# A change to a kernel

A Trainium2 kernel in raw Bass. Each change is traced through the code before it is run; then its result is given, and at the end why.

## The inputs

From the reference program:

~~~python
D_MODEL = 1024
BATCH = 1
SEQ = 1024
DEPTH = 1
HEAD_DIM = 64
ATT_GROUPS = ((128, 1), (512, 4), (2048, 16))
HEADS_PER_GROUP = 4
N_ATT_HEADS = HEADS_PER_GROUP * len(ATT_GROUPS)
ATT_WIDTH = N_ATT_HEADS * HEAD_DIM
ATT_MERGED = HEADS_PER_GROUP * HEAD_DIM
BLK = 128
POOL_WINDOWS = (2, 4, 8, 16)
POOL_GROUP_WIDTH = 3 * D_MODEL // 16
POOL_WIDTH = POOL_GROUP_WIDTH * len(POOL_WINDOWS)
D_FF = 4 * D_MODEL
N_IN = 3 * ATT_WIDTH + POOL_WIDTH + 2 * D_MODEL
NORM_EPS = 1e-6
ALIBI_MAX_BIAS = 8.0
GRID_W = 64
N_ATT_HEADS_2 = 8
ATT_HEAD_DIM = 64
D_ATT = N_ATT_HEADS_2 * ATT_HEAD_DIM
WIN_H_MAX = 8
WIN_W = 16
Q_BLOCK_W = 16
KV_BLOCK_W = Q_BLOCK_W + WIN_W
N_COL_BLOCKS = GRID_W // Q_BLOCK_W
D_REC = D_MODEL
N_REC_BLOCKS = 16
REC_BLOCK = D_REC // N_REC_BLOCKS
CONV_W = 4
LRU_C = 8.0
N_DIR = 2
D_FF_2 = 4 * D_MODEL
EPS = 1e-6
D_IN = 3 * D_ATT + 2 * D_REC + 2 * D_MODEL
SPLITS = [int(v) for v in np.cumsum([D_ATT, D_ATT, D_ATT, D_REC, D_REC, D_MODEL])]
def setup_inputs(seed=0):
    out = dict(first_inputs(seed))
    for name, value in second_inputs(seed + 1).items():
        if name != "x":
            out[name + "_2"] = value
    return out
def setup_inputs(seed=0):
    import zlib
    import numpy as np
    out = dict(_drawn_inputs(seed))
    spreads = {}
    factors = {'norm_mix_g': 4.162, 'norm_mlp_g': 3.072, 'rpb_2': 64.0, 'b_rg_a_2': 8.0, 'b_rg_i_2': 8.0}
    for name, (base, spread) in spreads.items():
        noise = np.random.default_rng([zlib.crc32(name.encode()), seed]).standard_normal(out[name].shape)
        drawn = base * np.exp(spread * noise) if base else spread * noise
        out[name] = __import__('jax').numpy.asarray(drawn.astype(out[name].dtype))
    for name, factor in factors.items():
        out[name] = (out[name] * factor).astype(out[name].dtype)
    return out
~~~

## The kernel

This version passes the check below. Parts that the changes do not touch are left out, as marked.

~~~python
from contextlib import ExitStack
import numpy as np
import concourse.bass as bass
from concourse import mybir
F32 = mybir.dt.float32
FR = mybir.dt.float32r
ALU = mybir.AluOpType
ACT = mybir.ActivationFunctionType
AXX = mybir.AxisListType.X
P = 128
S = 1024
D = 1024
# ... lines 13 to 16 left out
N_PAIR1 = 6
# ... lines 18 to 47 left out
EXTRA = 4
U_OUT = 8
U_ATT2, U_GAT0, U_GATT, U_REC, U_MRG2 = 3 * N_PAIR2 + EXTRA + 1, 3, 6, 25, 15
SPREADS = (1, 2, 3)
NORM_ORDER = [(k, c) for c in range(2) for k in (4, 5, 6, 7, 2, 3, 0, 1)]
EARLY = 4
NPAIR = 16
NKT = 16
A11, A12, A21, A22 = range(4)
H11, H21, H22, H12, HT = 0, 1, 2, 3, 4
B11, T1, B21, B22, T3, T2, T4 = range(7)
DRAM_BLOCK = {B11: 0, B21: 1, B22: 2, T1: 3, T2: 4, T3: 5, T4: 6}
FF_STEPS = ((A22, T4, 0, True), (A11, B11, 1, True), (A21, T3, 0, False),
            (A11, T2, 1, False), (A22, T1, 0, True), (A12, B21, 1, True))
LAST_R = 2
class Stage:
    def __init__(self, u, t, a, d):
        self.u, self.t, self.a, self.d = u, t, a, d
STAGES = {}
_u = _t = _a = _d = 0
for _name, _nu, _na, _nd in (
        ("att1", N_GATE, 1, 0), ("mrg1", 12, 0, 0), ("out1", U_OUT, 0, 8),
        ("att2", U_ATT2, U_ATT2, 0), ("gat0", U_GAT0, 0, 5), ("gatt", U_GATT, 3, 3),
        ("rec", U_REC, 49, 0), ("mrg2", U_MRG2, 7, 8), ("out2", U_OUT, 0, 8)):
    STAGES[_name] = Stage(_u, _t, _a, _d)
    _t += {"att1": N_GATE, "mrg1": 22}.get(_name, _na + _nd)
    _u, _a, _d = _u + _nu, _a + _na, _d + _nd
N_UNITS = _u
U_MIX, U_AO, T_MIX, T_AO = (16, 17), (24, 25), 16, 28
U_PO = [18 + n if n < 6 else 20 + n for n in range(KT)]
# ... lines 78 to 84 stand in the diff
        base = (nc.sbuf_base + 31) // 32 * 32
        A0 = base
        B0 = A0 + 64 * KB
        G0 = B0 + 64 * KB
        W0 = G0 + 32 * KB
        Z0 = W0 + 24 * KB
        T0 = Z0 + 8 * KB + 256
        C0 = T0 + 16 * KB + 64
        def at(name, shape, off, dt=F32):
            return nc.alloc_sbuf_tensor_at(name, shape, dt, offset=off)
        a_hi = at("a_hi", [P, KT, S], A0, FR)
        a_lo = at("a_lo", [P, KT, S], A0 + 32 * KB, FR)
        b_hi = at("b_hi", [P, KT, S], B0, FR)
        b_lo = at("b_lo", [P, KT, S], B0 + 32 * KB, FR)
        res = at("res", [P, KT, S], G0)
        zt = at("zt", [P, 2, S], Z0)
        w_raw = at("w_raw", [P, 2, S], W0)
        w_hi = at("w_hi", [P, 2, S], W0 + 8 * KB, FR)
        w_lo = at("w_lo", [P, 2, S], W0 + 16 * KB, FR)
        sq = at("sq", [P, 2, S], T0)
        sqsum = at("sqsum", [P, S], T0 + 8 * KB)
        diag = at("diag", [P, KT, P], T0 + 12 * KB)
        sqsum_g = at("sqsum_g", [P, S], Z0)
        sqh = at("sqh", [P, 4, HC], T0)
        e_diag = at("e_diag", [P, 2, 4, P], Z0 + 4 * KB)
        ntmp = at("ntmp", [P, 2 * KT - EARLY, HC], B0)
        og = at("og", [P, N_PAIR1, S], B0)
        qkv1 = at("qkv1", [P, 2, 3, S], B0 + 24 * KB)
        vtok1 = at("vtok1", [P, 2, 8, P], B0 + 48 * KB)
        qk1l = at("qk1l", [P, 2, 3, S], B0 + 24 * KB, FR)
        qk1h_at = ((B0 + 56 * KB, B0 + 60 * KB), (G0 + 16 * KB, G0 + 20 * KB))
        qk1h = [[at(f"qk1h{p}{n}", [P, S], o_at, FR) for n, o_at in enumerate(
            qk1h_at[p % 2] if p < 5 else (B0 + 24 * KB, B0 + 36 * KB))] for p in range(N_PAIR1)]
# ... lines 118 to 292 left out
        sems = {}
        def sem(name):
            if name not in sems:
                sems[name] = ctx.enter_context(nc.semaphore(name))
            return sems[name]
        s_w = [sem("s_w0"), sem("s_w1")]
        s_whi, s_wlo = sem("s_whi"), sem("s_wlo")
        s_mm, s_outA, s_outD = sem("s_mm"), sem("s_outA"), sem("s_outD")
        def V(name, i=0, n=1):
            return vec[:, VEC[name] + i:VEC[name] + i + n]
        def bank(set_, n):
            return pa[:, n] if set_ else ps[n // 2][:, n % 2]
        N2, N6 = 6 * NKT, 8
        def pairs_before(b):
            return N_PROJ + NPAIR * (b - 1)
        XORD = {}
        for k in range(4):
            for o in (B11, T1):
                XORD[o, k] = len(XORD)
        for k in range(4):
            for o in (B21, B22):
                XORD[o, k] = len(XORD)
        for o in (T3, T2, T4):
            for k in range(4):
                XORD[o, k] = len(XORD)
        NX = len(XORD)
        def x_count(b, o, k):
            return KT + 4 + NX * (b - 1) + XORD[o, k] + 1
        def raw_of(i, n):
            raw = f_raw[i % 2]
# ... lines 323 to 330 stand in the diff
            if not first:
                sp.wait_ge(s_wlo, u - 1)
            sp.dma_start(w_raw[:, slot:slot + 1], wstream[:, bass.ds(u, 1)]).then_inc(s_w[slot], 16)
        def split_hi(act, u, slot, half_u, t_free, n=S):
            act.wait_ge(s_w[slot], 16 * (half_u + 1))
            if t_free is not None:
                act.wait_ge(s_mm, t_free)
            nc.scalar.activation(w_hi[:, slot, 0:n], w_raw[:, slot, 0:n], ACT.Copy).then_inc(s_whi, 1)
        def split_lo(dve, u, slot, t_free, n=S):
            dve.wait_ge(s_whi, u + 1)
            if t_free is not None:
                dve.wait_ge(s_mm, t_free)
            nc.vector.tensor_tensor(w_lo[:, slot, 0:n], w_raw[:, slot, 0:n], w_hi[:, slot, 0:n].bitcast(F32),
                                    ALU.subtract).then_inc(s_wlo, 1)
        def product(slot, out, xh, xl, k, first, last, kk=None, m=P, wofs=None, kp=P):
            kk = k if kk is None else kk
            wofs = kk * P if wofs is None else wofs
            mm = None
            for n, (w, x) in enumerate(((w_hi, xh), (w_hi, xl), (w_lo, xh))):
                for c in range(2):
                    mm = nc.tensor.matmul(out[0:m, c], w[0:kp, slot, wofs:wofs + m],
                                          x[0:kp, k, c * HC:(c + 1) * HC],
                                          start=first and n == 0, stop=last and n == 2)
            return mm
        def unit8(pe, u, slot, t, xh, xl, m=P, kp=P, nk=KT):
            pe.wait_ge(s_wlo, u + 1)
            mm = None
            for k in range(nk):
                mm = product(slot, pair(t), xh, xl, k, k == 0, k == nk - 1, m=m, kp=kp)
            mm.then_inc(s_mm, 1)
        @block.sync
        def _(sp):
# ... lines 363 to 545 left out
            for k in range(N_PAIR1):
                if k:
                    if k + 1 < N_PAIR1:
# ... lines 549 to 554 left out
                if k + 1 < N_PAIR1:
                    load_unit(sp, 2 * k + 8, 0)
                gate_store(2 * k + 4)
                if k + 1 < N_PAIR1:
# ... lines 559 to 595 left out
            sp.wait_ge(sem("s_stored"), 16 * (KT - 2))
            for o in range(3):
                sp.dma_start(braw[:, 2 * o:2 * o + 2], bias2[0, :, 2 * o:2 * o + 2]).then_inc(sem(f"s_braw{o}"), 16)
            sp.wait_ge(sem("s_nle"), 2 * KT)
            sp.wait_ge(sem("s_ebc"), 3)
            sp.dma_start(msk[:], mask2).then_inc(sem("s_cst"), 16)
            units(STAGES["att2"].u + 6, STAGES["out2"].u + 2)
            out_stage(2, x2)
            mlp(2)
            for c in range(2):
                for k in range(KT):
                    sp.wait_ge(sem("s_nrm"), KT * (c + 1) + k + 1)
                    sp.dma_start(outT[k * P:(k + 1) * P, half(c)], res[:, k, half(c)]).then_inc(sem("s_stored"), 16)
            sp.wait_ge(sem("s_stored"), 16 * (KT - 2) + 32 * KT)
        def tile_of(idx):
            return idx % 2, idx // 2
        def window_of(i):
            return i % 2, i // 2
        def has_prev(g, i):
            return (g == 0 and i > 0) or (g == 1 and i % 2 == 1)
        def stat(x, b, j):
            p, idx = divmod(j, UNITS_PER_PAIR)
            hh, i = tile_of(idx)
            c = 32 * (p // 2) + 4 * i + 2 * (p % 2) + hh if b == 1 else j
            return x[:, c:c + 1]
        def width(b, j):
            p, idx = divmod(j, UNITS_PER_PAIR)
            if b == 2:
                return 384
# ... lines 625 to 631 stand in the diff
        NS1 = N_PAIR1 * STEPS_PER_PAIR
        END1 = NS1 + 4
        def fill_of(b, s):
            if b == 2:
                return 18 if s < NP_[b] * STEPS_PER_PAIR else 24
            return 12 if s < 40 else 6
        def unit_at(b, s):
            n0 = 48 * AHEAD + (PREFILL if b == 1 else 0) + sum(fill_of(b, i) for i in range(s))
            m = (n0 + fill_of(b, s)) // 48 - 1
            return m if m >= AHEAD and n0 < 48 * (m + 1) else None
        def unit_of(m):
            return divmod(m, 3)[::-1] if m < 3 * N_PAIR2 else ("extra", m - 3 * N_PAIR2)
        def score_operand(b, p, n):
            if b == 1:
                return qkv1[:, p % 2, n + 1], qk1h[p][n][:], qk1l[:, p % 2, n + 1]
            hi = att2_lo[:, 2 + n] if p == 0 else (att2_lo if n else att2_hi)[:, p]
            return qk2[:, p % 2, n], hi, qk2l[:, p % 2, n]
        def probs(b, j):
            return pt1[:, j % 4] if b == 1 else pt2[j % 4][:]
        def operands_split(b, p, n):
            return (2 * N_PAIR1 if b == 2 else 0) + 2 * p + n + 1
        def scored_unit(s):
            m = unit_at(2, s) if s >= 0 else None
            which, p = unit_of(m) if m is not None else (None, None)
            return (p, which - 1) if which in (1, 2) else None
        def att_unit(which, p):
            return 3 * p + which
        def done_before(s, n):
# ... lines 660 to 667 stand in the diff
            nc.gpsimd.memset(ones[:], 1.0).then_inc(sem("s_pc"), 1)
            nc.gpsimd.memset(mhalf[:], -0.5).then_inc(sem("s_pc"), 1)
            def end_power(b, c):
                pool.wait_ge(sem("s_ms"), 2 * (b - 1) + c + 2)
                n = 2 if b == 1 else 1
                nc.gpsimd.tensor_tensor(er[:, c, 0:n].rearrange("p a i -> p (a i)"),
                                        em[:, c, 0:n].rearrange("p a i -> p (a i)"), mhalf[:, 0:4 * n], ALU.pow
                                        ).then_inc(sem("s_rstd"), 1)
            pool.wait_ge(sem("s_pc"), 2)
            pool.wait_ge(sem("s_ms"), 1)
            nc.gpsimd.tensor_tensor(rstd[:], ms[:], mhalf[:], ALU.pow).then_inc(sem("s_rstd"), 1)
            pool.wait_ge(sem("s_rb"), 1)
            pool.wait_ge(sem("s_prod1"), 7 * LASTP + 3)
            nc.gpsimd.memset(win[:, :, 0:PADL], 0.0).then_inc(sem("s_win"), 1)
            nwin = [1]
            def windows(t):
                if t:
                    pool.wait_ge(sem("s_pooled"), t)
                z = zf[:, t]
                for lv in range(LEVELS[t]):
                    dst, src, shift = win[:, lv % 2], win[:, 1 - lv % 2], 1 << lv
                    pool.wait_ge(sem("s_win"), nwin[0])
                    if lv == 0:
                        nc.gpsimd.tensor_tensor(dst[:, PADL + 1:], z[:, 1:], z[:, 0:S - 1], ALU.add
                                                ).then_inc(sem("s_win"), 1)
                        ins = nc.gpsimd.tensor_tensor(dst[:, PADL:PADL + 1], z[:, 0:1], dst[:, PADL - 1:PADL], ALU.add)
                        nwin[0] += 1
                    elif t in SPLIT_TILES and lv == LEVELS[t] - 1:
                        nc.gpsimd.tensor_tensor(dst[64:, PADL:], src[64:, PADL:], src[64:, PADL - shift:SP_ - shift],
# ... lines 697 to 727 left out
        def _(act):
# ... lines 729 to 745 left out
            def gate_tanh(m):
                act.wait_ge(sem("s_gev"), {0: 2, 1: 1}.get(m, m + 1))
                nc.scalar.activation(gate_at(m), gate_at(m), ACT.Tanh, scale=0.5).then_inc(sem("s_gtanh"), 1)
# ... lines 749 to 757 left out
            def proj_hi(i, n):
                act.wait_ge(sem(f"s_pw{i % 2}"), 32 * (i // 2 + 1))
                if n in F_SUM:
                    act.wait_ge(sem("s_fsum"), 4 * i + F_SUM[n])
                if i == 0:
                    if n < 4:
                        act.wait_ge(s_mm, 3 + n // 2)
                    if n == 6:
                        act.wait_ge(sem("s_sqs"), 7)
                else:
                    act.wait_ge(sem("s_prod1"), 7 * (i - 1) + n + 1)
                nc.scalar.activation(p_w[n][0][:], proj_weight(i, n), ACT.Copy, scale=-1.0 if n == 6 else 1.0
                                     ).then_inc(sem("s_ohi"), 1)
# ... lines 771 to 779 left out
                    act.wait_ge(sem("s_bc"), 1)
                dst, src = {0: (p_p1[:], 0), 1: (p_p5[:], 2), 4: (p_p7, 3)}[n]
                nc.scalar.activation(dst, proj_bank(i, src), ACT.Copy).then_inc(sem("s_pcp"), 1)
            def first_operand_hi(p, n):
                raw, hi, _ = score_operand(1, p, n)
                act.wait_ge(sem(f"s_ldq{p % 2}"), 48 * (p // 2 + 1))
                if p == N_PAIR1 - 1:
                    act.wait_ge(sem("s_vt"), VB[1] * (p + n))
                if p >= 2:
                    act.wait_ge(sem("s_S"), UNITS_PER_PAIR * (p - 1))
                elif p == 0:
                    act.wait_ge(sem("s_prod1"), 7 * LASTP + 5)
                else:
                    act.wait_ge(sem("s_pjsc"), 3 * N_PROJ)
                nc.scalar.activation(hi, raw, ACT.Copy, scale=0.125 if n == 0 else 1.0).then_inc(sem("s_qhi"), 1)
            def first_units():
                act.wait_ge(s_mm, 1)
                nc.scalar.activation(gate_at(0), pair_flat(0), ACT.Copy).then_inc(s_outA, 1)
                split_hi(act, 2, 0, 1, 1)
                for k in range(4):
                    scaled_input(k)
                split_hi(act, 3, 1, 1, 2)
                scaled_input(4)
                t_hi(T1)
                for k in range(5, KT):
                    scaled_input(k)
                copy_rb(0)
                for m in (1, 0):
                    gate_tanh(m)
                proj_hi(0, 0)
# ... lines 810 to 826 stand in the diff
                        if n == 4 or i and n < 2:
                            proj_copy(i, n, n)
                        proj_hi(i + 1, n)
                i = LASTP
                proj_copy(i, 1, 0)
                proj_copy(i, 4, 1)
                proj_copy(i, 0, 3)
                split_hi(act, N_START, 0, N_START // 2, None)
                first_operand_hi(0, 0)
                first_operand_hi(0, 1)
                act.wait_ge(sem("s_prod1"), 7 * N_PROJ)
                split_hi(act, N_START + 1, 1, N_START // 2, None)
            def first_attention():
                s_S, s_max, s_exp, s_T, s_pt, s_pv, s_oev, s_vt, s_vev = [sem(f"s_{x}") for x in (
                    "S", "max", "exp", "T", "pt", "pv", "oev", "vt", "vev")]
                def v_out(n):
                    p, bt = divmod(n, VB[1])
                    act.wait_ge(s_vt, n + 1)
                    if p >= 2:
                        act.wait_ge(s_pv, UNITS_PER_PAIR * (p - 1))
                    nc.scalar.activation(vtok1[:, p % 2, 4 * bt:4 * bt + 4].rearrange("p a c -> p (a c)"),
                                         pa[:, 2], ACT.Copy).then_inc(s_vev, 1)
                def exp(j):
                    w = width(1, j)
                    act.wait_ge(s_max, j + 1)
                    nc.scalar.activation(sm1[:, j % 4, 0:w], sm1[:, j % 4, 0:w], ACT.Exp, bias=stat(negm, 1, j),
                                         accum_out=stat(lsum, 1, j)).then_inc(s_exp, 1)
                def probs_pair(k):
                    w = width(1, 2 * k)
                    act.wait_ge(s_T, 2 * k + 2)
                    if k >= 2:
                        act.wait_ge(s_pv, 2 * k - 2)
                    h = 2 * k % 4
                    nc.scalar.activation(pt1[:, h:h + 2, 0:w], pa[:, 2, 0:2 * w].rearrange("p (h w) -> p h w", h=2),
                                         ACT.Copy).then_inc(s_pt, 2)
                def o_out(c):
                    p, chunk = divmod(c, 2)
                    act.wait_ge(s_pv, UNITS_PER_PAIR // 2 * (c + 1))
                    if c in (8, 10):
                        act.wait_ge(sem("s_gst0" if c == 8 else "s_gst1"), 16 * 7)
                    src = pa[:, 3]
                    dil = DIL[p // 2]
                    dst = og[:, p]
                    if dil > 1:
                        zc = dil // 2
                        dst = dst.rearrange("p (l z) -> p z l", z=dil)[:, zc * chunk:zc * chunk + zc]
                        src = src.rearrange("p (z l) -> p z l", z=zc)
                    else:
                        dst = dst[:, chunk * HC:(chunk + 1) * HC]
                    nc.scalar.activation(dst, src, ACT.Copy).then_inc(s_oev, 1)
                def unit_hi(m):
                    split_hi(act, m + 2, m % 2, (m + 2) // 2, m + 1)
                act.wait_ge(sem("s_fc"), 3 * N_PROJ)
                for n in range(VB[1]):
# ... lines 881 to 888 stand in the diff
                        o_out((s - 7) // 4)
                    for hh in range(2):
                        if s < NS1:
                            exp(2 * s + hh)
                    if s in PHI_STEPS:
                        pool_hi(PHI_STEPS[s])
                    if next_operand(s, OP_STEP):
                        first_operand_hi(*next_operand(s, OP_STEP))
                    if done_before(s, 1) is not None:
                        unit_hi(done_before(s, 1))
                    if done_before(s, 3) is not None:
                        gate_tanh(done_before(s, 3))
                unit_hi(N_GATE - 1)
                gate_tanh(N_GATE - 1)
            def second_attention():
                st = STAGES["att2"]
                s_S, s_max, s_exp, s_T, s_pt, s_pv, s_oev, s_vt, s_vev = [sem(f"s_{x}") for x in (
                    "S", "max", "exp", "T", "pt", "pv", "oev", "vt", "vev")]
                npair = NP_[2]
                nt = npair * UNITS_PER_PAIR
                def unit_hi(m):
                    u = st.u + m
                    split_hi(act, u + 2, u % 2, (u + 2) // 2, st.t + m + 1)
                def unit_out(m):
                    which, p = unit_of(m)
                    t = st.t + m
                    act.wait_ge(s_mm, t + 1)
                    if which == "extra":
                        e = p
# ... lines 918 to 922 left out
                        if e == 0:
                            act.wait_ge(s_vt, C2 + VB[2] * npair)
                        if e == 2:
                            act.wait_ge(s_S, J2 + UNITS_PER_PAIR * (npair - 1))
# ... lines 927 to 929 left out
                    if which == 0 and p >= 1:
                        act.wait_ge(s_vt, C2 + VB[2] * p)
# ... lines 932 to 955 left out
                def v_out(n):
                    p, bt = divmod(n, VB[2])
                    act.wait_ge(s_vt, C2 + n + 1)
                    if n == 0:
                        act.wait_ge(sem("s_res"), 16 * KT + 32)
                    if n == VB[2]:
                        act.wait_ge(sem("s_stored"), 16 * (KT - 2))
                    if p >= 2:
                        act.wait_ge(s_pv, J2 + UNITS_PER_PAIR * (p - 1))
                    nc.scalar.activation(vtok2[:, p % 2, 4 * bt:4 * bt + 4].rearrange("p a c -> p (a c)"),
                                         pa[:, 2], ACT.Copy).then_inc(s_vev, 1)
# ... lines 967 to 987 left out
                for m in range(3):
                    unit_hi(m)
                    if m == 2:
                        v_out(0)
# ... lines 992 to 994 left out
                for n in range(1, VB[2]):
                    v_out(n)
                unit_hi(3)
                unit_out(3)
                ns = npair * STEPS_PER_PAIR
                for s in range(ns + 2):
                    p, q = divmod(s, STEPS_PER_PAIR)
                    done = unit_at(2, s - 1) if s else None
                    batch = p + 1 < npair and V_STEP[2] <= q < V_STEP[2] + VB[2]
                    if batch and s % 2 == 0:
                        v_out(VB[2] * (p + 1) + q - V_STEP[2])
                    if s < ns:
                        exp(2 * s)
                    if batch and s % 2:
                        v_out(VB[2] * (p + 1) + q - V_STEP[2])
# ... lines 1010 to 1023 left out
                    if p + 1 < npair and q in (1, 5, 7):
# ... lines 1025 to 1027 left out
                a2_hi(npair - 1)
                unit_hi(3 * npair + EXTRA)
                unit_out(3 * npair + EXTRA)
# ... lines 1031 to 1061 left out
                src = pa[32 * g:32 * g + 4, 2 * st_:2 * st_ + 2].rearrange("p c n -> p (c n)")
                dst = mrow[g][:] if st_ == 0 else lrow[:, g]
                dil = DIL[g]
                if dil > 1:
                    dst = dst.rearrange("p (l z) -> p z l", z=dil)
                    src = src.rearrange("p (z l) -> p z l", z=dil)
                nc.scalar.activation(dst, src, ACT.Copy).then_inc(sem("s_rowc"), 1)
            def unit_split(u):
                split_hi(act, u, u % 2, u // 2, T_END[u - 2])
            def mixed_hi(i):
                act.wait_ge(s_mm, T_MIX + i + 1)
                if i == 0:
                    act.wait_ge(sem("s_pooled"), NPOOL)
                nc.scalar.activation(mix_hi[i][:], pair_flat(T_MIX + i), ACT.Copy, scale=V("p_scale", i)
                                     ).then_inc(sem("s_pmhi"), 1)
            def row_exp(g):
                act.wait_ge(sem("s_rowd"), g + 1)
                nc.scalar.activation(mrow[g][:], mrow[g][:], ACT.Exp, scale=-1.0).then_inc(sem("s_rowe"), 1)
            def att_hi(a):
                act.wait_ge(sem("s_mgd"), 2 * (a + 1))
                nc.scalar.activation(att1_hi[:, a], og[:, a], ACT.Copy).then_inc(sem("s_ahi"), 1)
            for i in range(3):
                row_out(i)
                mixed_hi(i)
            unit_split(U_PO[0])
            mixed_hi(3)
            row_out(3)
            row_exp(0)
            mixed_hi(4)
# ... lines 1091 to 1099 stand in the diff
            for n in range(2):
                unit_split(U_AO[n])
            for n in (6, 7):
                unit_split(U_PO[n])
            def merged_hi(b, k):
                if b == 1:
                    act.wait_ge(sem("s_mrg"), k + 3 if k < 4 else k + 1)
                    if k in (4, 5):
                        act.wait_ge(sem("s_prod"), 9 + k)
                else:
                    act.wait_ge(s_outD, STAGES["mrg2"].d + k + 1)
                nc.scalar.activation(a_hi[:, k], (mres if b == 1 else res)[:, k], ACT.Copy, scale=0.5
                                     ).then_inc(sem("s_mhi"), 1)
            def out_stage(b):
                st = STAGES[f"out{b}"]
                n = b
                if b == 1:
                    for k in range(KT - 2):
                        merged_hi(1, k)
                    for k in range(2):
                        split_hi(act, st.u + k, k, (st.u + k) // 2, T_END[U_PO[6 + k]])
                        merged_hi(1, KT - 2 + k)
                gain = "g_mlp" if b == 1 else "g_ln2"
                def opnd_hi(o, k, src):
                    nc.scalar.activation(opnd[o][0][:, k], src, ACT.Copy).then_inc(sem("s_xh"), 1)
                def bw_out(m):
                    act.wait_ge(s_outD, st.d + m + 1)
                    nc.scalar.activation(bw[:, m], zt[:, m % 2], ACT.Copy, scale=V(gain, m)).then_inc(sem("s_bw"), 1)
                def opnd_his(m):
                    act.wait_ge(sem("s_bw"), KT * b + m + 1)
# ... lines 1130 to 1469 left out
        def _(dve):
# ... lines 1471 to 1641 left out
            def first_operand_lo(p, n):
                raw, hi, lo = score_operand(1, p, n)
                dve.wait_ge(sem("s_qhi"), operands_split(1, p, n))
                if n == 0:
                    nc.vector.scalar_tensor_tensor(out=lo, in0=raw, scalar=0.125, in1=hi.bitcast(F32),
                                                   op0=ALU.mult, op1=ALU.subtract).then_inc(sem("s_qlo"), 1)
                    return
                nc.vector.tensor_tensor(lo, raw, hi.bitcast(F32), ALU.subtract).then_inc(sem("s_qlo"), 1)
            def first_units():
# ... lines 1651 to 1671 left out
                dve.wait_ge(sem("s_gst0"), 32)
# ... lines 1673 to 1675 left out
            def projections():
# ... lines 1677 to 1708 left out
                proj_first(i, 5)
                proj_scale(i, 1, 0, 2)
                first_operand_lo(0, 0)
                first_operand_lo(0, 1)
                dve.wait_ge(sem("s_prod1"), 7 * N_PROJ)
                proj_out_tile(i, 0, 1, proj_bank(i, 2))
                proj_scale(i, 0, 1, 3)
                split_lo(dve, N_START + 1, 1, None)
            def first_attention():
                s_S, s_add, s_max, s_T = sem("s_S"), sem("s_add"), sem("s_max"), sem("s_T")
                def add_max(j):
                    p, idx = divmod(j, UNITS_PER_PAIR)
                    hh, i = tile_of(idx)
                    w = width(1, j)
                    dve.wait_ge(s_S, j + (3 if j % 4 < 2 else 1))
                    if j >= 4:
                        dve.wait_ge(s_T, j - 3)
                    c0 = 256 * (j // 2 % 2)
                    g = p // 2
                    dist = dist2 if g == 2 else dist0[:, 256 - w:256]
                    nc.vector.scalar_tensor_tensor(out=sm1[:, j % 4, 0:w], in0=dist,
                                                   scalar=-SLOPE[2 * p + hh] * DIL[g], in1=pa[:, j % 2, c0:c0 + w],
                                                   op0=ALU.mult, op1=ALU.add).then_inc(s_add, 1)
                    dve.wait_ge(s_add, j + 1)
                    nc.vector.tensor_reduce(stat(negm, 1, j), sm1[:, j % 4, 0:w], axis=AXX, op=ALU.max,
                                            negate=True).then_inc(s_max, 1)
                for s in range(END1):
                    if s < NS1:
                        add_max(2 * s)
# ... lines 1738 to 1748 stand in the diff
                        pool_lo(PLO_STEPS[s])
                split_lo(dve, N_GATE + 1, 1, N_GATE)
                gate_out(N_GATE - 1)
            def second_attention():
                st = STAGES["att2"]
                s_S, s_add, s_max, s_exp, s_T = [sem(f"s_{x}") for x in ("S", "add", "max", "exp", "T")]
                npair = NP_[2]
                def add_max(j):
                    dve.wait_ge(s_S, J2 + j + 1)
                    if j >= 4:
                        dve.wait_ge(s_T, J2 + j - 3)
                    dve.wait_ge(sem("s_bm"), j + 1)
                    nc.vector.tensor_tensor(sm2[:, j % 4], bm[:, j % 4], pa[:, j % 2, 0:384], ALU.add).then_inc(s_add, 1)
                    dve.wait_ge(s_add, J2 + j + 1)
                    nc.vector.tensor_reduce(stat(negm, 2, j), sm2[:, j % 4], axis=AXX, op=ALU.max,
                                            negate=True).then_inc(s_max, 1)
                def normalise(j):
                    dve.wait_ge(s_exp, J2 + j + 1)
                    nc.vector.reciprocal(rl[:, j:j + 1], stat(lsum, 2, j)).then_inc(sem("s_rl"), 1)
                    dve.wait_ge(sem("s_rl"), j + 1)
                    nc.vector.tensor_scalar(sm2[:, j % 4], sm2[:, j % 4], rl[:, j:j + 1], None,
                                            ALU.mult).then_inc(sem("s_pn2"), 1)
                def weights(m):
                    split_lo(dve, st.u + m + 2, (st.u + m) % 2, st.t + m + 1)
                def operand_lo(p, n):
                    raw, hi, lo = score_operand(2, p, n)
                    dve.wait_ge(sem("s_qhi"), operands_split(2, p, n))
                    nc.vector.tensor_tensor(lo, raw, hi.bitcast(F32), ALU.subtract).then_inc(sem("s_qlo"), 1)
                for m in range(AHEAD):
# ... lines 1778 to 1786 left out
                ns = npair * STEPS_PER_PAIR
# ... lines 1788 to 1799 left out
                a2_lo(npair - 1)
                weights(3 * npair + EXTRA)
# ... lines 1802 to 1846 left out
            def unit_split(u):
                split_lo(dve, u, u % 2, T_END[u - 2])
# ... lines 1849 to 1866 left out
                nc.vector.tensor_tensor(og[:, 2 * g + a, cs], og[:, 2 * g + a, cs], pa[:, nb % 4], ALU.mult
                                        ).then_inc(sem("s_bcu"), 1)
                if g == 2:
                    dve.wait_ge(sem("s_bcu"), nb)
                    link(nc.vector.tensor_tensor(og[:, a, cs], og[:, a, cs], og[:, 2 + a, cs], ALU.add))
                    dve.wait_ge(sem("s_bcu"), nb + 1)
                    nc.vector.tensor_tensor(og[:, a, cs], og[:, a, cs], og[:, 4 + a, cs], ALU.add
                                            ).then_inc(sem("s_mgd"), 1)
            def merged_lo(b, k):
                dve.wait_ge(sem("s_mhi"), KT * (b - 1) + k + 1)
                nc.vector.scalar_tensor_tensor(out=a_lo[:, k], in0=(mres if b == 1 else res)[:, k], scalar=0.5,
                                               in1=a_hi[:, k].bitcast(F32), op0=ALU.mult, op1=ALU.subtract
                                               ).then_inc(sem("s_msplit"), 1)
            def reciprocal_of_sum(c):
                link(nc.vector.reciprocal(mmin[:, half(c)], lrow[:, 0, half(c)]))
            mixed_lo(0)
            dve.wait_ge(sem("s_rowc"), 2)
            link(nc.vector.tensor_tensor(mmin[:], mrow[0][:], mrow[1][:], ALU.min))
            mixed_lo(1)
            mixed_lo(2)
            dve.wait_ge(sem("s_rowc"), 3)
            link(nc.vector.tensor_tensor(mmin[:], mmin[:], mrow[2][:], ALU.min))
            unit_split(U_PO[0])
            nc.vector.tensor_tensor(mrow[0][:], mrow[0][:], mmin[:], ALU.subtract).then_inc(sem("s_rowd"), 1)
            mixed_lo(3)
            nc.vector.tensor_tensor(mrow[1][:], mrow[1][:], mmin[:], ALU.subtract).then_inc(sem("s_rowd"), 1)
            mixed_lo(4)
            nc.vector.tensor_tensor(mrow[2][:], mrow[2][:], mmin[:], ALU.subtract).then_inc(sem("s_rowd"), 1)
            mixed_lo(5)
            for g in range(3):
# ... lines 1897 to 1912 stand in the diff
            for g in range(3):
                nc.vector.tensor_tensor(wrow[32 * g:32 * g + 4], mrow[g][:], mmin[:], ALU.mult
                                        ).then_inc(sem("s_wts"), 1)
            pool_gated(2)
            unit_split(U_PO[4])
            for nb in range(6):
                merge(nb)
            pool_gated(3)
            unit_split(U_PO[5])
            for nb in range(6, 12):
                merge(nb)
            pool_gated(4)
            for a in range(2):
                dve.wait_ge(sem("s_ahi"), a + 1)
                nc.vector.tensor_tensor(att1_lo[:, a], og[:, a], att1_hi[:, a].bitcast(F32),
                                        ALU.subtract).then_inc(sem("s_alo"), 1)
            unit_split(U_AO[0])
            pool_gated(5)
            unit_split(U_AO[1])
            att_gated(0)
            att_gated(1)
            add_branch(0, 6, 7)
            att_gated(2)
            add_branch(1, 7, 8)
            att_gated(3)
            add_branch(2, 0, 9)
            att_gated(4)
            unit_split(U_PO[6])
            for n in range(5, 8):
                att_gated(n)
            unit_split(U_PO[7])
# ... lines 1944 to 1947 left out
            for k in range(2):
                split_lo(dve, STAGES["out1"].u + k, k, T_END[U_PO[6 + k]])
# ... lines 1950 to 2410 left out
        def _(pe):
# ... lines 2412 to 2522 left out
            def attention(b):
# ... lines 2524 to 2528 left out
                npair = NP_[b]
# ... lines 2530 to 2560 left out
                def v_batch(n):
                    p, bt = divmod(n, VB[b])
                    if b == 1:
                        pe.wait_ge(sem(f"s_ldq{p % 2}"), 48 * (p // 2 + 1))
                    else:
                        pe.wait_ge(s_outA, st.a + att_unit(0, p) + 1)
                    if n:
                        pe.wait_ge(s_vev, v0 + n)
                    for a in range(4):
                        if b == 1:
                            src = qkv1[:, p % 2, 0, (4 * bt + a) * P:(4 * bt + a + 1) * P]
                        else:
                            src = v2[:, bt, a * P:(a + 1) * P]
                        mm = nc.tensor.transpose(pa[:, 2, a * P:(a + 1) * P], src, ident)
                    mm.then_inc(s_vt, 1)
                    batches[0] = n + 1
# ... lines 2577 to 2623 left out
                def values(j):
# ... lines 2625 to 2627 left out
                    if idx == 0:
                        pe.wait_ge(s_vev, v0 + VB[b] * (p + 1))
# ... lines 2630 to 2638 left out
                            if a == 0:
                                pe.wait_ge(s_pt, j0 + j + hh + 1)
                            mm = nc.tensor.matmul(pa[64 * hh:64 * hh + 64, 3, (i % 4) * P:(i % 4 + 1) * P],
                                                  vtok[:, p % 2, blk, 64 * hh:64 * hh + 64],
                                                  probs(b, j + hh)[:, a * P:(a + 1) * P], start=(a == 0), stop=(a == nb - 1))
                            if a == nb - 1:
                                mm.then_inc(s_pv, 1)
                at_fill = 48 * AHEAD
                if b == 1:
                    pe.wait_ge(sem("s_fc"), 3 * LASTP)
                    pe.wait_ge(sem("s_pj11"), LASTP)
                    for n in range(VB[1]):
                        fill(1, at_fill, at_fill + PREFILL // VB[1])
                        at_fill += PREFILL // VB[1]
                        v_batch(n)
                else:
                    first_units()
                    fill(2, 96, 48 * 3)
                    pe.wait_ge(sem("s_nd"), 2 * KT)
                    for n in range(VB[2]):
                        v_batch(n)
                        fill(2, 48 * 3 + 48 // VB[2] * n, 48 * 3 + 48 // VB[2] * (n + 1))
                ns = npair * STEPS_PER_PAIR
                def double_step(s, at):
                    p, q = divmod(s, STEPS_PER_PAIR)
                    n = fill_of(1, s)
                    if s % 2 == 0:
                        for step in (s, s + 1):
                            if s < ns:
                                scores(2 * step)
# ... lines 2669 to 2678 stand in the diff
                        transpose_pair(s - 2)
                    fill(1, at + at_pair, at + n)
                    return at + n
                def single_step(s, at):
                    p, q = divmod(s, STEPS_PER_PAIR)
                    n = fill_of(2, s)
                    cuts = (0, n // 3, 2 * n // 3)
                    if s < ns:
                        scores(2 * s)
                    if s >= 3 and s % 2:
                        values(2 * (s - 3))
                        values(2 * (s - 2))
                    if p + 1 < npair and V_STEP[2] <= q < V_STEP[2] + VB[2]:
                        pe.wait_ge(s_pt, j0 + 2 * (s - 1))
                        v_batch(VB[2] * (p + 1) + q - V_STEP[2])
                    for hh in range(2):
                        fill(2, at + cuts[hh], at + cuts[hh + 1])
                        if 1 <= s <= ns:
                            transpose_probs(2 * (s - 1) + hh)
                    fill(2, at + cuts[2], at + n)
                    return at + n
                for s in range(ns + (4 if b == 1 else 2)):
                    at_fill = double_step(s, at_fill) if b == 1 else single_step(s, at_fill)
            pe.wait_ge(sem("s_pc"), 1)
            keep_busy(26)
            fill(1, 0, 96)
            stats(0)
            fill(1, 96, 120)
            broadcast(0)
# ... lines 2708 to 2710 left out
            pe.wait_ge(sem("s_oev"), 2 * N_PAIR1)
# ... lines 2712 to 2742 left out
            def pool_out(m):
                u, t = U_PO[m], T_PO[m]
# ... lines 2745 to 2747 left out
                for k in range(NPOOL):
                    if (m, k) in SPREAD_AT:
                        spread(SPREAD_AT[m, k])
# ... lines 2751 to 2969 left out
def weight_stream(i):
# ... lines 2971 to 2984 left out
    for n in range(KT):
        out[:, U_AO[n // 4], 2 * (n % 4):2 * (n % 4) + 2] = tiles(i["w_att_out"][0], n)
        out[:, U_PO[n], 0:NPOOL] = tiles(i["w_pool_out"][0], n)
# ... lines 2988 to 3138 left out
~~~

## The check

Each version is built for the chip and then run in the instruction-level simulator with its race detector on. The run must end, and the outputs must be finite and agree with the reference within bounds. A version can fail by a data race, a semaphore race, a deadlock, NaN or inf, wrong values, a read of memory that it has not written, or a refusal by the build. The simulator fills memory that was never written with NaN and refuses most reads of bytes that still belong to an earlier tile.

## Change 1, to the kernel above

~~~diff
--- before.py
+++ after.py
@@ -78,7 +78,7 @@
 T_PO = [22 + n if n < 6 else 30 + n for n in range(KT)]
 T_END = {U_MIX[0]: 19, U_MIX[1]: 22, U_AO[0]: 32, U_AO[1]: 36}
 T_END.update({U_PO[n]: T_PO[n] + 1 for n in range(KT)})
-SPREAD_AT = {(3, 1): 0, (3, 4): 1, (4, 1): 2, (4, 4): 3}
+SPREAD_AT = {(3, 2): 0, (3, 5): 1, (4, 2): 2, (4, 5): 3}
 def build(nc, xT, wstream, wproj, wff1, wff2, vecs, consts, mask2, bias2, outT, x2, hres, hff, proj, gates):
     ctx = ExitStack()
     with ctx:
@@ -323,8 +323,8 @@
             return (raw[:, 0, 0:HC], f_s12[:, 0], raw[:, 0, HC:S], f_s34[:, 1], f_s34[:, 0], f_s12[:, 1],
                     raw[:, 1, HC:S])[n]
         F_SUM = {1: 1, 5: 2, 3: 3, 4: 4}
-        PHI_STEPS = {9: 0, 17: 1, 25: 2, 33: 3, 41: 4, 46: 5}
-        PLO_STEPS = {12: 0, 20: 1, 28: 2, 36: 3, 44: 4, 48: 5}
+        PHI_STEPS = {9: 0, 17: 1, 25: 2, 33: 3, 41: 4, 42: 5}
+        PLO_STEPS = {12: 0, 20: 1, 28: 2, 36: 3, 42: 4, 43: 5}
         LASTP = N_PROJ - 1
         block = ctx.enter_context(nc.Block())
         def load_unit(sp, u, slot, first=False):
@@ -625,7 +625,7 @@
             return 256 if has_prev(p // 2, tile_of(idx)[1]) else 128
         VB = {1: 2, 2: 4}
         NP_ = {1: N_PAIR1, 2: N_PAIR2}
-        V_STEP = {1: 5, 2: 3}
+        V_STEP = {1: [5] * 4 + [4, 0], 2: 3}
         OP_STEP = 4
         J2, C2 = N_PAIR1 * UNITS_PER_PAIR, 2 * N_PAIR1
         STEPS_PER_PAIR = 8
@@ -660,8 +660,6 @@
             return unit_at(1, s - n) if s >= n else None
         def next_operand(s, at):
             p, q = divmod(s, STEPS_PER_PAIR)
-            if p + 2 == N_PAIR1:
-                at += 1
             return (p + 1, q - at) if p + 1 < N_PAIR1 and at <= q < at + 2 else None
         @block.gpsimd
         def _(pool):
@@ -810,17 +808,18 @@
                 proj_hi(0, 1)
                 t_hi(T3)
                 t_hi(T2)
+                act.wait_ge(sem("s_gst0"), 16)
+                gate_tanh(2)
                 proj_hi(0, 2)
                 proj_hi(0, 3)
-                act.wait_ge(sem("s_gst0"), 16)
                 act.wait_ge(sem("s_gst1"), 16)
                 t_hi(T4)
                 proj_copy(0, 0, 0)
+                gate_tanh(3)
                 proj_hi(0, 4)
                 proj_copy(0, 1, 1)
-                for m in (2, 3):
-                    proj_hi(0, m + 3)
-                    gate_tanh(m)
+                proj_hi(0, 5)
+                proj_hi(0, 6)
             def projections():
                 for i in range(LASTP):
                     for n in range(7):
@@ -881,8 +880,8 @@
                     v_out(n)
                 for s in range(END1):
                     p, q = divmod(s, STEPS_PER_PAIR)
-                    if p + 1 < N_PAIR1 and V_STEP[1] <= q < V_STEP[1] + VB[1]:
-                        v_out(VB[1] * (p + 1) + q - V_STEP[1])
+                    if p + 1 < N_PAIR1 and V_STEP[1][p] <= q < V_STEP[1][p] + VB[1]:
+                        v_out(VB[1] * (p + 1) + q - V_STEP[1][p])
                     if 2 <= s < NS1 + 2:
                         probs_pair(s - 2)
                     if s >= 7 and (s - 7) % 4 == 0:
@@ -1091,9 +1090,10 @@
             row_exp(1)
             mixed_hi(5)
             row_exp(2)
+            unit_split(U_PO[1])
             row_out(4)
             row_out(5)
-            for n in range(1, 6):
+            for n in range(2, 6):
                 unit_split(U_PO[n])
             for a in range(2):
                 att_hi(a)
@@ -1738,11 +1738,11 @@
                         add_max(2 * s + 1)
                     if done_before(s, 1) is not None:
                         gate_out(done_before(s, 1))
+                    if next_operand(s, OP_STEP + 1):
+                        first_operand_lo(*next_operand(s, OP_STEP + 1))
                     if done_before(s, 2) is not None:
                         m = done_before(s, 2)
                         split_lo(dve, m + 2, m % 2, m + 1)
-                    if next_operand(s, OP_STEP + 1):
-                        first_operand_lo(*next_operand(s, OP_STEP + 1))
                     if s + 1 in PHI_STEPS:
                         pooled(PHI_STEPS[s + 1])
                     if s in PLO_STEPS:
@@ -1897,16 +1897,17 @@
                 dve.wait_ge(sem("s_rowc"), g + 4)
                 dve.wait_ge(sem("s_rowe"), g + 1)
                 link(nc.vector.tensor_tensor(lrow[:, g], lrow[:, g], mrow[g][:], ALU.mult))
+                if g == 0:
+                    unit_split(U_PO[1])
             link(nc.vector.tensor_tensor(lrow[:, 0], lrow[:, 0], lrow[:, 1], ALU.add))
-            unit_split(U_PO[1])
             link(nc.vector.tensor_tensor(lrow[:, 0], lrow[:, 0], lrow[:, 2], ALU.add))
-            reciprocal_of_sum(0)
             def pool_gated(n):
                 gate_product(mres[:, n] if n < 6 else gslot[:, n], n, 1 if n < 6 else 2, T_PO[n])
             def att_gated(n):
                 gate_product(gslot[:, (6 + n) % 8] if n < 6 else mres[:, n], (6 + n) % 8, 1 if n < 2 else 2, T_AO + n)
             pool_gated(0)
             unit_split(U_PO[2])
+            reciprocal_of_sum(0)
             reciprocal_of_sum(1)
             pool_gated(1)
             unit_split(U_PO[3])
@@ -2669,10 +2670,10 @@
                         for step in (s - 4, s - 3):
                             if s >= 4:
                                 values(2 * step)
-                    batch = p + 1 < npair and V_STEP[1] <= q < V_STEP[1] + VB[1]
+                    batch = p + 1 < npair and V_STEP[1][p] <= q < V_STEP[1][p] + VB[1]
                     if batch:
                         pe.wait_ge(s_pt, j0 + 2 * (s - 2))
-                        v_batch(VB[1] * (p + 1) + q - V_STEP[1])
+                        v_batch(VB[1] * (p + 1) + q - V_STEP[1][p])
                     at_pair = n // 2 if batch else 0
                     fill(1, at, at + at_pair)
                     if 2 <= s < ns + 2:
~~~

### Trace

1. The hunks in order.
 - `SPREAD_AT`: the four spreads move one k later in `pool_out(3)` and `pool_out(4)`.
 - `PHI_STEPS`/`PLO_STEPS`: tile 5 moves from 46/48 to 42/43, and tile 4's low part from 44 to 42.
 - `V_STEP[1]` becomes a list; pair 4 runs its batches at q = 4, 5. This touches `pa[:, 2]`, `vtok1`, `s_vt` and `s_vev`.
 - `next_operand` loses its `+1` for p = 4.
 - ACT `first_units`: `gate_tanh(2)` and `gate_tanh(3)` come earlier, as does the `s_gst0` wait.
 - `v_out` takes the new indexing.
 - ACT `unit_split(U_PO[1])` goes before `row_out(4)`.
 - DVE `first_operand_lo` goes before `split_lo`.
 - DVE `unit_split(U_PO[1])` goes inside the g loop, and `reciprocal_of_sum(0)` after `pool_gated(0)`.
 - PE batch takes the new indexing.

2. Spreads. `pool_out` loops k over `NPOOL` = 6 tiles (the DVE runs `mixed_lo(0)` to `mixed_lo(5)`), so k = 2 and k = 5 both exist and all four spreads are still emitted in order. Does the DVE wait for a spread that the PE holds behind a later DVE item? The DVE order is the `s_wts` products, `pool_gated(2)`, `unit_split(U_PO[4])`, merges 0..5, `pool_gated(3)`, `unit_split(U_PO[5])`, merges 6..11. Spreads 0 and 1 need weights produced before `pool_gated(2)`. Pool output 4 has its low weights split before merge 0. The forward chain holds; the spread body is left out.

3. List indexing. `END1` = 52, so s = 48..51 gives p = 6 against a list of length 6. Both users test `p + 1 < N_PAIR1` (or `npair`) first, so `V_STEP[1][6]` is never evaluated. Entry 5, value 0, is never used either. In attention 2 `V_STEP[2]` stays the integer 3.

4. Batches for p = 0: q = 5, 6 as before. For p = 4 they are s = 36 and 37, n = 10 and 11. On the PE at s = 36: scores of steps 36 and 37, values of steps 32 and 33, then a wait for `s_pt` ≥ 68. ACT delivers 68 in `probs_pair(33)` at its step 35, before step 36. Bank `pa[:, 2]` has therefore been read. `v_batch(10)` also waits for `s_vev` ≥ 10, given by `v_out(9)` at s = 30.
 ACT at step 36 runs `v_out(10)` first and `probs_pair(34)` second, matching the PE, which batches before `transpose_pair(34)`.

5. Is `vtok1[:, 1]` still in use by pair 3? `v_out` with p = 5 waits for `s_pv` ≥ 16·4 = 64, all values of steps 0..31. The PE issues steps 30 and 31 at s = 34, ahead of the batch at 36. The wait both protects the buffer and can be met.

6. Operands of pair 5. `qk1h[5]` sits at B0 + 24 KB and B0 + 36 KB, which are the V thirds of `qkv1` slots 0 and 1. Now hi(5,0) runs at s = 36 and hi(5,1) at 37. The first waits for `s_vt` ≥ 10 (pair 4's V transposed), the second for `s_vt` ≥ 12. The twelfth batch is on the PE at s = 37, and ACT's own `v_out(11)` at 37 already waits for it. So V of pair 5 is not overwritten before its transposes finish. Scores of pair 5 start at s = 40; lo(5,0) and lo(5,1) run on the DVE at 37 and 38.

7. Can the load of pair 5 arrive too late to break a cycle? Gate unit 12 gets its tanh near ACT step 36, after that step's operand. On the printed SP loop the k = 4 load section precedes `gate_store(12)`, so it appears not to need that tanh. What the load itself waits for is left out. Its slot demands pair 3's scores, issued by s = 30.

8. DVE swap of operand and split. `first_operand_lo` at step s waits only for `s_qhi`, raised by ACT at step s−1 before `unit_hi`. For lo(5,1) the chain is ACT 37, PE batch 37, `s_pt` ≥ 70, ACT `probs_pair(34)` at 36. PE fills up to 37 need weights that splits at earlier DVE steps gave, since a unit takes four steps of 12. The delayed `split_lo` is not in the chain.

9. Pooling. `pooled(5)` now runs at DVE step 41, ahead of `pool_lo(4)` at 42; formerly 45 after 44. Does `pooled(5)` overwrite what tile 4's split still reads, or wait for that split? The Pool side shows `z = zf[:, t]`, one slice per tile, and the only handback is `s_pooled` ≥ t before `windows(t)`. `windows(5)` needs `s_pooled` ≥ 5, given at step 40, so the DVE merely stalls at 41 until the Pool ends. ACT `pool_hi(4)` is at 41 and `pool_hi(5)` at 42; `pool_lo(4)` and `pool_lo(5)` follow at 42 and 43. The bodies of `pooled`, `pool_hi` and `pool_lo` are left out, so whether they share a buffer is not shown.

10. ACT `first_units`. `gate_tanh(2)` waits for `s_gev` ≥ 3 and `gate_tanh(3)` for ≥ 4. The tanh order stays 1, 0, 2, 3, so SP counts keep their meaning. Gate 2's product needs `s_mm` ≥ 3, which `proj_hi(0, 0)` already waited for. The `s_gst0` wait still precedes `t_hi(T4)`. A cycle could come from the DVE evacuating gate 2 after work needing `proj_hi(0, 2)`, or gate 3 after work needing `proj_hi(0, 4)`; those DVE lines are left out. All seven `proj_hi(0, n)` remain, in order 0..6, so `s_ohi` counts match.

11. `U_PO[1]` = 19, slot 1. `split_hi` waits for `T_END[17]` = 22; `mixed_hi(5)` has already waited for 16 + 6 = 22. On the DVE, g = 0 needs `s_rowc` ≥ 4 and `s_rowe` ≥ 1, both from before the ACT split; then `split_lo` needs `s_whi` ≥ 20, after `row_exp(2)`, fed by `s_rowd` = 3 from earlier DVE lines. g = 1 needs `row_out(4)`, which ACT runs after its split without needing the DVE. Units stay in order 18, 19, 20 for `s_wlo`.

12. The reciprocal. It reads `lrow[:, 0]` after both linked adds and writes `mmin`, whose subtracting readers are earlier in the DVE queue. The Trainium skill (VectorE page) warns that queue order alone does not make a same-engine read after write safe; here each add and reciprocal goes through `link`, whose body is left out. Both halves still precede the `s_wts` products.

13. The forecast weighs these. The riskiest new access is hi(5,1) over pair 5's raw V, closed by `act.wait_ge(sem("s_vt"), VB[1] * (p + n))` = 12. Residual risk lies in the reordered `pooled(5)`/`pool_lo(4)` and in the early tanh, neither contradicted by a printed line. A pass is expected.

Verdict before the run: it passes the check (chance of passing: 77 in 100).

### Result

The version passed the check. It also gave the right result on a Trainium2 chip.

## Why change 1 passed

A near version failed with a semaphore race:

~~~text
SemaphoreRace: Activation (I-1867) waits for semaphore $120 s_gst0 >= 16, which can be met by SP (I-285) (incremented it to 16) and also by SP (I-290) (incremented it to 32): on hardware the wait may pass after either.
~~~

From that version to this one:

~~~diff
--- before.py
+++ after.py
@@ -809,8 +809,8 @@
                 t_hi(T3)
                 t_hi(T2)
+                act.wait_ge(sem("s_gst0"), 16)
                 gate_tanh(2)
                 proj_hi(0, 2)
                 proj_hi(0, 3)
-                act.wait_ge(sem("s_gst0"), 16)
                 act.wait_ge(sem("s_gst1"), 16)
                 t_hi(T4)
~~~

The place most easily broken is ACT `first_units`, where `gate_tanh(2)` moves ahead. SP stores are counted on `s_gst0`; the message shows SP taking it to 16 (I-285) and then 32 (I-290). The store body is left out, but the second increment likely belongs to the gate 2 store, which must follow that gate's tanh.

In the near version `gate_tanh(2)` stood before `act.wait_ge(sem("s_gst0"), 16)`. The second store could then be in flight while ACT still waited for 16, so either SP increment could meet the wait, which is the reported race. The passing version puts the wait directly before `gate_tanh(2)`. ACT's queue is in order, so the tanh that releases the second store runs only after the wait has passed, and only the first store can meet it. `act.wait_ge(sem("s_gst1"), 16)` stands before `gate_tanh(3)` in the same way. The original kernel had both waits before both tanhs.

The rule comes from the message, and the Trainium skill's DMA page agrees: two DMAs in flight on one semaphore can fill a count with the later one's early engine completions, before the earlier has landed. On this version the check passed and the chip result was right; the near version on a chip is not run.

The trace in hindsight. The deciding place is step 10, and it stops short. It recounts the tanh order 1, 0, 2, 3 correctly, but checks the `s_gst0` wait only against `t_hi(T4)` and asks only about a cycle; it never asks whether a second SP increment could meet `>= 16` once `gate_tanh(2)` has run. Step 13 therefore names `s_vt` ≥ 12 as the riskiest access; that count is right, but it is not where the near version broke.

Steps 2, 7, 9, 10 and 12 rest partly on left-out bodies, and the tanh of gate 12 "near ACT step 36" in step 7 is a guess. The pass settles, for the checker, the doubts over `pooled(5)` before `pool_lo(4)` and over a cycle from the early tanh.

To carry over. When an instruction that releases a later DMA store is moved earlier on its engine, check that each wait for a lower count of that store's semaphore on the same engine still comes before it, or that the later store's increment is ordered after the increments which that wait counts.
